# A change to a kernel

A Trainium2 kernel in Tile. Each change is traced through the code before it is run; then its result is given, and at the end why.

## The inputs

From the reference program:

~~~python
D_MODEL = 1024
BATCH = 1
SEQ = 256
DEPTH = 1
HEAD_DIM = 64
MOBA_HEADS = 8
NSA_HEADS = 8
NSA_GROUPS = 2
NSA_HPG = NSA_HEADS // NSA_GROUPS
N_HEADS_TOTAL = MOBA_HEADS + NSA_HEADS
MOBA_WIDTH = MOBA_HEADS * HEAD_DIM
NSA_WIDTH = NSA_HEADS * HEAD_DIM
NSA_KV_WIDTH = NSA_GROUPS * HEAD_DIM
MOBA_BLOCK = 256
MOBA_TOPK = 3
CMP_LEN = 32
CMP_STRIDE = 16
CMP_HIDDEN = 256
SEL_BLOCK = 64
SEL_TOPN = 16
WINDOW = 512
NUM_BUCKETS = 32
MAX_DISTANCE = 1024
Q_CHUNK = 64
EPS = 1e-6
NEG = -1e30
BIG = 1e30
SPLIT_SIZES = (MOBA_WIDTH, MOBA_WIDTH, MOBA_WIDTH, MOBA_WIDTH, NSA_WIDTH, NSA_KV_WIDTH, NSA_KV_WIDTH, NSA_KV_WIDTH, NSA_KV_WIDTH, NSA_KV_WIDTH, NSA_KV_WIDTH, 3 * NSA_HEADS, NSA_WIDTH, 2 * D_MODEL)
IN_WIDTH = sum(SPLIT_SIZES)
DEPTH_2 = 2
GRID_W = 64
CTX_LEN = 256
N_Q_HEADS = 8
N_KV_HEADS = 2
ATTN_WIDTH = N_Q_HEADS * HEAD_DIM
KV_WIDTH = 2 * N_KV_HEADS * HEAD_DIM
CONV_CH = D_MODEL - ATTN_WIDTH
CONF_K = 31
ROPE_AXIS_DIM = HEAD_DIM // 2
Q_BLOCK = 128
def setup_inputs(seed=0):
    out = dict(first_inputs(seed))
    for name, value in second_inputs(seed + 1).items():
        if name != "x":
            out[name + "_2"] = value
    for name, value in third_inputs(seed + 2).items():
        if name != "x":
            out[name + "_3"] = value
    return out
def setup_inputs(seed=0):
    import zlib
    import numpy as np
    out = dict(_drawn_inputs(seed))
    spreads = {}
    factors = {'q_norm_a': 2.928,
     'k_norm_a': 3.3,
     'q_norm_b': 4.051,
     'k_norm_cmp': 5.12,
     'k_norm_sel': 4.935,
     'k_norm_win': 4.574,
     'cmp_pos_k': 5.923,
     'cmp_pos_v': 2.68,
     'ev_q_g_2': 8.0,
     'ev_k_g_2': 8.0,
     'ev_ln_b_2': 4.265,
     'mem_norm_3': 8.0,
     'gla_gate_b_3': 3.329,
     'gla_out_norm_3': 13.427,
     'mem_qk_norm_3': 8.0,
     'conv_b_3': 2.91}
    for name, (base, spread) in spreads.items():
        noise = np.random.default_rng([zlib.crc32(name.encode()), seed]).standard_normal(out[name].shape)
        drawn = base * np.exp(spread * noise) if base else spread * noise
        out[name] = jnp.asarray(drawn.astype(out[name].dtype))
    for name, factor in factors.items():
        out[name] = (out[name] * factor).astype(out[name].dtype)
    return out
~~~

## The kernel

This version passes the check below. Parts that the changes do not touch are left out, as marked.

~~~python
import math
from contextlib import ExitStack
import numpy as np
import concourse.bass as bass
import concourse.tile as tile
from concourse import mybir
F32 = mybir.dt.float32
F32R = mybir.dt.float32r
I32 = mybir.dt.int32
U32 = mybir.dt.uint32
AF = mybir.ActivationFunctionType
OP = mybir.AluOpType
AX = mybir.AxisListType
PSUM = bass.MemoryType.PSUM
S, D, EPS, NEG = 256, 1024, 1e-6, -1e30
PB = [g * 4 + j for j in range(4) for g in range(2)]
def _cols(a, n):
    return list(range(a, a + n))
def _heads(base, order, width=64):
    return [base + h * width + i for h in order for i in range(width)]
def _plan():
    p = {}
    ga = [_cols(0, 512), _cols(512, 512), _cols(1024, 512), _heads(2048, PB), _cols(2560, 512),
          _cols(3072, 256) + [3328 + h * 3 + b for b in range(3) for h in PB]]
    p["w_in_a"] = ("w_in", 0, None, ga, 4)
    gb = [_cols(1536, 256), _cols(1792, 256), _heads(3352, PB[:4]), _heads(3352, PB[4:])]
    gb += [_cols(3864 + 128 * i, 128) + _cols(4888 + 128 * i, 128) for i in range(8)]
    p["w_in_b"] = ("w_in", 0, None, gb, 8)
    half = [_cols(0, 512), _cols(512, 512)]
    p["br_a"] = ("w_branch_a", 0, None, half, 4)
    p["br_b"] = ("w_branch_b", 0, _heads(0, PB), half, 4)
    p["out1"] = ("w_out", 0, None, half, 4)
    p["ev_q"] = ("ev_w_in_2", 0, None, [_heads(0, PB)], 4)
    p["ev_kv"] = ("ev_w_in_2", 0, None, [_cols(512, 256)], 8)
    p["ev_ug"] = ("ev_w_in_2", 0, None, [_cols(768 + 128 * i, 128) + _cols(1280 + 128 * i, 128) for i in range(4)], 8)
    p["ev_out"] = ("ev_w_out_2", 0, _heads(0, PB) + _cols(512, 512), half, 4)
    sc = []
    for i in range(8):
        sc += _cols(1024 + 128 * i, 128) + _cols(2048 + 128 * i, 128) + _cols(128 * i, 128)
    p["sc_in"] = ("sc_w_in_2", 0, None, [sc[256 * i:256 * i + 256] for i in range(12)], 8)
# ... lines 41 to 53 stand in the diff
    return p
_ROWS = {"w_branch_a": 512, "w_branch_b": 512, "w_down_3": 2816}
PLAN = _plan()
def _offsets():
    off, at = {}, 0
    for key, (name, l, rows, groups, nk) in PLAN.items():
        kt = _ROWS.get(name, 1024) // 128
        off[key] = []
        for g in groups:
            ch = []
            for k0 in range(0, kt, nk):
                n = min(nk, kt - k0)
                ch.append((at, k0, n, len(g)))
                at += 128 * n * len(g)
            off[key].append(ch)
    return off, at
OFF, DENSE_SIZE = _offsets()
def _pack_dense(inp):
    flat = np.empty(DENSE_SIZE, np.float32)
    for key, (name, l, rows, groups, nk) in PLAN.items():
        w = inp[name][l]
        if rows is not None:
            w = w[np.array(rows)]
# ... lines 77 to 82 left out
class Cols:
    def __init__(self):
        self.at, self.n, self.parts = {}, 0, []
    def add(self, name, a):
        a = np.asarray(a, np.float32)
        a = a.reshape(a.shape[0], -1)
        self.at[name] = (self.n, a.shape[1], a.shape[0])
        self.parts.append(a)
        self.n += a.shape[1]
    def array(self):
        out = np.zeros((128, self.n), np.float32)
        for (at, w, r), a in zip(self.at.values(), self.parts):
# ... lines 95 to 120 left out
    line = np.zeros((32, 384))
# ... lines 122 to 178 left out
    line = np.zeros((32, 384))
# ... lines 180 to 185 left out
    same = (p[:, None] // 64) == (p[None, :] // 64)
# ... lines 187 to 190 left out
RING_A, RING_B, MORE, SPLITS = 4, 3, 7, 3
PS_BUFS = {"acc": 3, "o": 1, "gen": 3}
def PACE(n):
    return 0 if n < 2 else 2
HOLD = 8
class Parts:
    def __init__(self, pool, tag, dt, per=2):
        self.pool, self.tag, self.dt, self.per, self.tiles = pool, tag, dt, per, {}
    def part(self, j):
        if j not in self.tiles:
            self.tiles[j] = self.pool.tile([128, self.per, S], self.dt, tag=f"{self.tag}{j}", name=self.tag, bufs=1)
        return self.tiles[j]
    def __getitem__(self, at):
        return self.part(at[1] // self.per)[(slice(None), at[1] % self.per) + tuple(at[2:])]
class Later:
    def __init__(self, parts, k0):
        self.parts, self.k0 = parts, k0
    def __getitem__(self, at):
        return self.parts[(at[0], at[1] + self.k0) + tuple(at[2:])]
class Kern:
    def __init__(self, tc, ctx, a, tabs):
        self.tc, self.nc, self.ctx, self.a, self.tabs = tc, tc.nc, ctx, a, tabs
        self.base = ctx.enter_context(tc.tile_pool(name="base", bufs=1))
        self.sm = ctx.enter_context(tc.tile_pool(name="small", bufs=2))
        self.sp = ctx.enter_context(tc.tile_pool(name="split", bufs=SPLITS))
        self.ps = ctx.enter_context(tc.tile_pool(name="psum", bufs=1, space=PSUM))
        ring = ctx.enter_context(tc.tile_pool(name="ring", bufs=RING_A))
        self.rings, self.turn = [(ring, RING_A)], 0
        self.gens, self.gturn = [(self.ps, PS_BUFS["gen"])], 0
        self.fill, self.nsplit, self.nslab, self.loads = None, 0, 0, []
        self.tab = {}
        self.load_table("t0")
        self.x = self.base.tile([128, 2, D], F32, name="x")
        for i in range(2):
            self.nc.sync.dma_start(self.x[:, i], a["x"][128 * i:128 * i + 128])
        self.ident, self.flip = self.t("ident"), self.t("flip")
        self.ones = self.base.tile([128, 128], F32, name="ones")
        self.nc.vector.memset(self.ones, 1.0)
# ... lines 229 to 232 left out
        for k, (at, w, r) in self.tabs[name].at.items():
# ... lines 234 to 243 left out
        at = self.gturn % sum(c for _, c in self.gens)
# ... lines 245 to 252 left out
        at = self.turn % sum(c for _, c in self.rings)
# ... lines 254 to 258 left out
    def step(self, n=1):
        for _ in range(n):
            if self.fill is not None and next(self.fill, 0) == 0:
# ... lines 262 to 281 left out
    def across(self, col, pool, name):
        n = col.shape[-1]
        if pool is None:
# ... lines 285 to 292 left out
    def split(self, hi, lo, src, scale=1.0, eng=None):
        if scale == 1.0:
            self.nc.scalar.copy(hi, src)
            (eng or self.nc.vector).tensor_tensor(lo, src, hi.bitcast(F32), op=OP.subtract)
        else:
            self.nc.scalar.activation(hi, src, AF.Copy, scale=scale)
            self.nc.vector.scalar_tensor_tensor(lo, src, scale, hi.bitcast(F32), op0=OP.mult, op1=OP.subtract)
    def weights(self, key, g, chunks=None, by=None):
        for at, k0, nk, width in (OFF[key][g] if chunks is None else [OFF[key][g][c] for c in chunks]):
# ... lines 302 to 304 left out
            self.loads.append(self.nc.sync.dma_start(w, src))
            w = w.rearrange("p (k c) -> p k c", c=width)
            if by is not None:
                self.nc.gpsimd.tensor_tensor(w, w, by[:, None, :].to_broadcast([128, nk, width]), op=OP.mult)
            step = min(nk, 1024 // width)
            for k in range(0, nk, step):
# ... lines 311 to 314 left out
                self.split(wh, wl, w[:, k:k + m], eng=self.nc.gpsimd if self.nsplit % 3 == 0 else None)
# ... lines 316 to 323 left out
    def rows(self, key, g, xs, nkt, evac, ps=None, chunks=None, by=None):
        width = OFF[key][g][0][3]
        if ps is None:
            ps = [self.acc(f"{key}{i}") for i in range(2)]
        xh, xl = xs
        for k0, nk, width, wh, wl in self.weights(key, g, chunks, by):
            for i, p in enumerate(ps):
                ts = slice(128 * i, 128 * i + 128)
                for k in range(nk):
                    kt = k0 + k
                    self.mm3(p[:, :width], xh[:, kt, ts], xl[:, kt, ts], wh[:, k], wl[:, k], kt == 0, kt == nkt - 1)
        if evac is not None:
            for i, p in enumerate(ps):
                evac(i, p[:, :width])
    def columns(self, key, g, xs, nkt, evac, m=128):
        width = OFF[key][g][0][3]
        ps = [self.acc(f"{key}{i}") for i in range(width // m)]
        xh, xl = xs
        for k0, nk, width, wh, wl in self.weights(key, g):
            for i, p in enumerate(ps):
                for k in range(nk):
                    kt = k0 + k
                    c = slice(i * m, i * m + m)
                    self.mm3(p[:m, :S], wh[:, k, c], wl[:, k, c], xh[:, kt], xl[:, kt], kt == 0, kt == nkt - 1)
        for i, p in enumerate(ps):
            evac(i, p[:m, :S])
    def residual(self, key, xs, nkt, mrow=None, pool=None, hook=None, gain=None):
        nc = self.nc
        ns = self.norm_state(gain=gain, fp=pool)
        def evac(g):
            def f(i, p):
                c = slice(512 * g, 512 * g + 512)
                nc.vector.tensor_tensor(self.x[:, i, c], self.x[:, i, c], p, op=OP.add)
                if i == 1:
                    self.norm_half(ns, self.x, g)
                    if hook is not None and g == 1:
# ... lines 360 to 363 left out
        if nch == 2:
            ps = self.four(key)
            ps = [ps[:2], ps[2:]]
            for c in range(2):
                for g in range(2):
                    by = None if mrow is None else mrow[:, 512 * g:512 * g + 512]
                    self.rows(key, g, xs, nkt, evac(g) if c else None, ps[g], [c], by)
        else:
            for g in range(2):
                self.rows(key, g, xs, nkt, evac(g))
        return ns
    def high(self):
        return self.base.tile([128, 8, S], F32R, tag="xh", name="xh")
    def low(self, pool=None, tag="xl", dt=F32R):
        return Parts(pool or self.base, tag, dt)
    def norm_state(self, pool=None, tag="xl", gain=None, fp=None, n=2):
        ns = {"ss": self.sm.tile([128, 2, n], F32, name=f"ss{n}"), "at": (pool, tag), "gain": gain, "fp": fp, "xh": None}
        if gain is None:
            ns["xt"] = self.low(pool, tag, F32)
        return ns
    def norm_half(self, ns, x, g):
        self.norm_part(ns, x, g, 512)
    def norm_part(self, ns, x, g, w):
        nc = self.nc
        x = x if isinstance(x, list) else [x[:, 0], x[:, 1]]
        if ns["gain"] is not None and g == 0:
            if ns["xh"] is None:
                ns["xh"] = self.high()
            ns["xl"] = self.low(*ns["at"])
        ps = [self.gen("nt") for _ in range(w // 256)]
        for t in range(2):
            j = self.sm.tile([128, 512], F32, tag="sq", name="sq", bufs=1)[:, :w]
            nc.scalar.activation(j, x[t][:, w * g:w * g + w], AF.Square, scale=1.0 / 32, accum_out=ns["ss"][:, t, g:g + 1])
            for k in range(w // 128):
                c = w * g + 128 * k
                nc.tensor.transpose(ps[k // 2][:, k % 2 * S + 128 * t:k % 2 * S + 128 * t + 128], x[t][:, c:c + 128], self.ident)
        for i, p in enumerate(ps):
            k = w * g // 128 + 2 * i
            if ns["gain"] is None:
                src = p.rearrange("p (k s) -> p k s", s=S)
                if i == 0:
                    nc.vector.tensor_copy(ns["xt"].part(k // 2), src)
                else:
                    nc.scalar.copy(ns["xt"].part(k // 2), src)
            else:
# ... lines 409 to 411 left out
                self.split(ns["xh"][:, k:k + 2], ns["xl"].part(k // 2), f)
# ... lines 413 to 421 left out
    def norm_columns(self, ns, gain, shift, xh, pool):
        nc = self.nc
        xl = self.low(*ns["at"])
        xh = self.high() if xh is None else xh
        r = self.across(self.norm_rstd(ns), pool, "ndiag")
        for j in range(4):
            f = pool.tile([128, 2, S], F32, tag="nf", name="nf", bufs=2)
# ... lines 429 to 431 left out
            if shift is None:
                self.split(xh[:, 2 * j:2 * j + 2], xl.part(j), f)
            else:
                for i in range(2):
                    k = 2 * j + i
                    s = shift[:, k:k + 1]
                    nc.scalar.activation(xh[:, k], f[:, i], AF.Identity, bias=s)
                    nc.vector.scalar_tensor_tensor(xl[:, k], f[:, i], s, xh[:, k].bitcast(F32), op0=OP.add, op1=OP.subtract)
        return xh, xl
    def head_rstd(self, x, heads, dim, pool):
        n = 2 * heads
        sq = pool.tile([128, 2, heads * dim], F32, tag="hsq", name="hsq", bufs=1)
# ... lines 444 to 452 left out
    def turn_rows(self, out, rows, ncol, scale=None, flip=False):
        nc = self.nc
        for c in range(0, ncol, 2):
            m = min(2, ncol - c)
            p = self.gen("tr")
            for j in range(m):
                for t in range(2):
                    o, r = p[:, j * S + 128 * t:j * S + 128 * t + 128], rows[:, t, 128 * (c + j):128 * (c + j) + 128]
# ... lines 461 to 465 left out
            if scale is None:
# ... lines 467 to 469 left out
    def causal_probs(self, pool, q, k, bias):
# ... lines 471 to 474 left out
        for i in range(2):
            nc.tensor.matmul(p[i][:, 128:384], q[i][:, 128:], k[i], start=True, stop=True)
        res = []
        for i in range(2):
            l = pool.tile([128, 384], F32, tag="l", name="l")
            e = pool.tile([128, 384], F32, tag="e", name="e", bufs=3)
            m = self.small(2, f"amax{i}")
            s = self.small(2, f"asum{i}")
            for j, (c, b) in enumerate(((slice(0, 128), bias[i][:, 128:]), (slice(128, 384), bias[i]))):
                nc.vector.tensor_tensor_reduce(out=l[:, c], in0=p[i][:, c], in1=b, scale=-1.0, scalar=3e38, op0=OP.add,
                                               op1=OP.min, accum_out=m[:, j:j + 1])
# ... lines 486 to 497 stand in the diff
        nc = self.nc
        w = 128 * nk
        pt = [pool.tile([128, nk, S], F32, tag=f"fpt{nk}{h}", name="fpt", bufs=1) for h in range(2)]
        hs = [slice(0, 64), slice(64, 128)]
        for tt in range(2):
            p = [self.gen("fsc") for _ in range(2)]
            for h in range(2):
                nc.tensor.matmul(p[h][:, :w], q[hs[h], 128 * tt:128 * tt + 128], kk[hs[h]], start=True, stop=True)
            for h in range(2):
                m, s = self.small(1, "fmax"), self.small(1, "fsum")
                nc.vector.tensor_reduce(m, p[h][:, :w], axis=AX.X, op=OP.max, negate=True)
# ... lines 509 to 516 left out
                nc.scalar.copy(pt[h][:, :, 128 * tt:128 * tt + 128], q2[:, :w].rearrange("p (i s) -> p i s", i=nk))
        for i in range(nk):
            for h in range(2):
                nc.tensor.matmul(o[hs[h]], v(i, h), pt[h][:, i], start=i == 0, stop=i == nk - 1, tile_position=(0, 64 * h))
    def toeplitz(self, out, rel, line, nh, masked):
# ... lines 522 to 524 left out
        with self.tc.tile_pool(name="toep", bufs=1) as pool:
# ... lines 526 to 533 left out
def block1(k):
    nc, tc, a = k.nc, k.tc, k.a
    ns = k.norm_state()
    for g in range(2):
        k.norm_half(ns, k.x, g)
    with ExitStack() as cx:
        pl = cx.enter_context(tc.tile_pool(name="b1", bufs=1))
        at = cx.enter_context(tc.tile_pool(name="b1at", bufs=2))
        k.load_table("t1", pl)
        t = k.t
        with tc.tile_pool(name="b1n", bufs=1) as np_:
# ... lines 545 to 548 left out
        ea = ey.enter_context(tc.tile_pool(name="b1ea", bufs=1))
# ... lines 550 to 552 left out
        yh = pl.tile([128, 8, S], F32R, name="yh")
        uz, yl = Parts(pl, "yl", F32, 1), Parts(pl, "yl", F32R, 1)
# ... lines 555 to 563 left out
        def row_group(g, out):
            def evac(i, p):
                nc.scalar.copy(out[:, i, :p.shape[-1]], p)
            k.rows("w_in_a", g, xs, 8, evac)
        def heads(rows, n, outs, flip=False):
            r = k.head_rstd(rows, n, 64, ea)
            qn = ea.tile([128, 2, 512], F32, tag="hsq", name="qn")[:, :, :64 * n]
            k.scale_heads(qn, rows, r, 64)
            for out, s, c, m in outs:
                k.turn_rows(out, qn[:, :, 128 * c:128 * (c + m)], m, s, flip)
        def raw():
            return ea.tile([128, 2, 512], F32, tag="raw", name="raw", bufs=2)
        cm = {}
        def compress():
# ... lines 578 to 600 left out
            for half in range(2):
                for i, nm in enumerate(("cmp_w1_k", "cmp_w1_v")):
                    w = k.slab(2048)
                    nc.sync.dma_start(w.rearrange("p (l f) -> p l f", f=256),
                                      a[nm][1024 * half:1024 * half + 1024].rearrange("(l p) f -> p l f", p=128))
                    for l in range(8):
                        lp = 8 * half + l
# ... lines 608 to 638 left out
            kn = ea.tile([32, 2, 64], F32, name="cmp_kn")
            for g in range(2):
                nc.vector.tensor_scalar(kn[:, g], kv[:32], r[:32], t("cmp_kmask")[:, g:g + 1], op0=OP.mult, op1=OP.mult)
            p = k.gen("cmp_k")
            nc.tensor.transpose(p[:, :32], kn.rearrange("p g d -> p (g d)"), k.ident[:32, :32])
# ... lines 644 to 651 left out
        def cmp_probs():
# ... lines 653 to 664 left out
            nc.vector.tensor_tensor(lf, lf, m[:, :, None].to_broadcast([128, 16, 16]), op=OP.subtract)
# ... lines 666 to 680 left out
            pt = pl.tile([128, 256], F32, name="cmp_ptt")
            nc.scalar.copy(pt, p[:, :256])
            cm["p"] = pt
        def finish(o, i):
            y = at.tile([128, S], F32, tag="y", name="y")
            nc.vector.scalar_tensor_tensor(y, o[:, :S], 0.5, uz[:, i], op0=OP.mult, op1=OP.mult)
            k.split(yh[:, i], yl[:, i], y)
        def probs(q, kk, b, g=(None, None)):
            pts = []
            for (e, s), gi in zip(k.causal_probs(at, q, kk, b), g):
                r = k.small(2, "arec")
                nc.vector.reciprocal(r, s)
                if gi is not None:
# ... lines 694 to 696 left out
                pts.append(k.turn_probs(at, e))
# ... lines 698 to 709 left out
        def moba(j):
            o = k.bank("o", "o")
            pts = probs([qta[h, j] for h in halves], [kta[h, j] for h in halves], [bias[:, 2 * j + i] for i in range(2)])
            pv(o, va, [128 * j, 128 * j + 64], pts, True, True)
            finish(o, j)
        def nsa(j):
            o = k.bank("o", "o")
            nc.tensor.matmul(o[:, :S], cm["v"].rearrange("p (j g) d -> p j (g d)", g=2)[:, j], cm["p"], start=True, stop=False)
            for w in range(2):
                pts = probs([qtb[h, j] for h in halves], [ksw[h, w] for h in halves],
                            [bias[:, 8 + 2 * j + i] for i in range(2)], [gate[:, :, 1 + w, 2 * j + i] for i in range(2)])
                pv(o, vsw[:, w], [0, 64], pts, False, w == 1)
            finish(o, 4 + j)
# ... lines 723 to 734 left out
        qb = raw()
# ... lines 736 to 744 left out
        heads(qb, 8, [(qtb, qs[:, 1:2], 0, 4)], True)
        heads(g4[:, :, 256:384], 2, [(ksw[:, 0:1], t("k_norm_sel"), 0, 1)])
        heads(g5[:, :, 0:128], 2, [(ksw[:, 1:2], t("k_norm_win"), 0, 1)])
# ... lines 748 to 750 left out
        qa, ka = raw(), raw()
# ... lines 752 to 757 left out
        heads(qa, 8, [(qta, qs[:, 0:1], 0, 4)], True)
        heads(ka, 8, [(kta, t("k_norm_a"), 0, 4)])
# ... lines 760 to 769 left out
        br, xh, xl = {}, k.high(), k.low()
        for g in range(2):
# ... lines 772 to 775 left out
            def evac_b(i, p):
# ... lines 777 to 779 left out
                k.split(xh[:, 4 * g + i], xl[:, 4 * g + i], m, 0.5)
            k.columns("br_a", g, (yh[:, 0:4], yl), 4, evac_a)
            k.columns("br_b", g, (yh[:, 4:8], Later(yl, 4)), 4, evac_b)
        k.step(99)
        return k.residual("out1", (xh, xl), 8)
class Ada:
    def __init__(self, k, pool):
        self.k, self.pool = k, pool
        nc, t, pl = k.nc, k.t, k.base
        k.load_table("ta")
        cc = t("cc")
        s = pl.tile([128, 16], F32, name="ada_s")
        self.st = pl.tile([128, 8, 32], F32, name="ada_st")
        nc.gpsimd.memset(self.st, 0.0)
        nc.scalar.activation(s, cc, AF.Tanh, scale=0.5)
        nc.vector.scalar_tensor_tensor(s, s, 1.0, cc, op0=OP.add, op1=OP.mult)
        nc.vector.tensor_scalar(self.st[:, :, 0:2], s.rearrange("p (k v) -> p k v", v=2), 0.5, None, op0=OP.mult)
        self.mc = [pl.tile([128, 6, 8, 2], F32, name=f"ada_m{l}") for l in range(2)]
    def steps(self):
        k, nc = self.k, self.k.nc
        for l in range(2):
            for j in range(3):
                p = self.pool.tile([128, 512], F32, tag="ada", name="ada")
                for kt in range(8):
# ... lines 804 to 808 left out
                    if kt == 7:
                        self.finish(l, j, p)
                    yield 1
    def finish(self, l, j, p):
        k, nc = self.k, self.k.nc
        ms = k.sm.tile([128, 512], F32, tag="sq", name="ada_ms", bufs=1)
        nc.scalar.copy(ms, p)
        q = k.gen("ada_t")
        for i in range(4):
            nc.tensor.transpose(q[:, 128 * i:128 * i + 128], ms[:, 128 * i:128 * i + 128], k.ident)
        qv = q.rearrange("p (i c) -> p i c", i=4)
        b = k.t(f"ada_b{l}").rearrange("p (m k) -> p m k", m=6)
        for c in range(4):
            m, h = 2 * j + c // 2, slice(4 * (c % 2), 4 * (c % 2) + 4)
            nc.vector.tensor_tensor(self.mc[l][:, m, h, :], qv[:, :, 32 * c:32 * c + 2],
                                    b[:, m, h, None].to_broadcast([128, 4, 2]), op=OP.add)
# ... lines 825 to 844 left out
def block2(k, ada, ns):
    nc, tc = k.nc, k.tc
    with ExitStack() as cx:
        pl = cx.enter_context(tc.tile_pool(name="b2", bufs=1))
        ring = cx.enter_context(tc.tile_pool(name="ring2", bufs=RING_B))
        k.rings.append((ring, RING_B))
# ... lines 851 to 866 left out
        return fin.finish()
class Cut:
    def __init__(self, room, bufs=1, **most):
        self.room, self.bufs, self.most, self.tags = [list(r) for r in room], bufs, most, {}
    def tile(self, shape, dt=F32, tag=None, name=None, bufs=None):
        n = math.prod(shape[1:])
        at = self.tags.setdefault(tag or name, [[], 0])
        while len(at[0]) < (bufs or self.bufs):
            m = self.most.get(tag or name, n)
            r = next(r for r in self.room if 2048 - r[1] >= m)
            at[0].append((r[0], r[1]))
            r[1] += m
        at[1] += 1
        w, c = at[0][at[1] % len(at[0])]
        a = w[:, c:c + n]
        names = [f"d{i}" for i in range(len(shape) - 1)]
        return a.rearrange(f"p ({' '.join(names)}) -> p {' '.join(names)}", **dict(zip(names, shape[1:]))) if len(names) > 1 else a
def even_mixer(k, ada, ns, bp, more):
    nc, tc, t = k.nc, k.tc, k.t
    with ExitStack() as cx:
# ... lines 887 to 895 left out
        cp = Cut([(w[1], 1664), (w[2], 1152), (w[3], 0), (w[5], 0), (w[6], 0)], hsq=1024)
        atp = Cut([(w[5], 0), (w[6], 0)], 2)
        yh = pl.tile([128, 8, S], F32R, name="ev_yh")
# ... lines 899 to 903 left out
        def gated(g):
            box = []
            def evac(i, p):
                if i == 0:
                    box.append(p)
# ... lines 909 to 934 left out
        def attend(j):
            o = k.bank("o", "ev_o")
            k.full_attention(atp, o[:, :S], qt[:, j], kt_, lambda i, h: v[:, i, 64 * h:64 * h + 64], 4)
            k.split(yh[:, j], yl[:, j], o[:, :S])
# ... lines 939 to 947 left out
        k.rows("ev_kv", 0, xs, 8, lambda i, p: nc.scalar.copy(kvr[:, i], p))
        k.rows("ev_q", 0, xs, 8, lambda i, p: nc.scalar.copy(qr[:, i], p))
# ... lines 950 to 954 left out
        cs = k.norm_columns(cs, *ada.gains(0, "norm10", 0, 1), yh, cp)
        kvc = cp.tile([128, 2, 256], F32, name="kvc")
        k.rows("ev_kv", 0, cs, 8, lambda i, p: nc.scalar.copy(kvc[:, i], p))
        yl = k.low(pl, "ev_yl")
        r = k.head_rstd(kvc[:, :, :128], 2, 64, cp)
        kn = cp.tile([128, 2, 128], F32, name="kn")
        k.scale_heads(kn, kvc[:, :, :128], r, 64)
        k.turn_rows(kt_[:, None, :256], kn, 1, t("ev_kgc"))
# ... lines 963 to 965 left out
        for rows, nh, gain, sc, out in ((kvr[:, :, :128], 2, "ev_kg", 1.0, kt_[:, None, 256:]), (qr, 8, "ev_qg", 0.125, qt)):
            w = 64 * nh
            r = k.head_rstd(rows, nh, 64, cp)
            n = cp.tile([128, 2, 512], F32, tag="evn", name="evn")[:, :, :w]
            k.scale_heads(n, rows, r, 64)
# ... lines 971 to 976 left out
            m = cp.tile([128, 2, 8, 32], F32, tag="nf", name="evm", bufs=2)[:, :, :nh]
            for half in range(2):
                x1, x2 = (nv[:, :, :, 32 * h:32 * h + 32] for h in (half, 1 - half))
                oh = o[:, :, :, 32 * half:32 * half + 32]
                b1, b2 = (tb[:, 2 * half + i, :, None, :].to_broadcast([128, 2, nh, 32]) for i in (0, 1))
                nc.vector.tensor_tensor(oh, x1, b1, op=OP.mult)
                nc.gpsimd.tensor_tensor(m, x2, b2, op=OP.mult)
                nc.vector.tensor_tensor(oh, oh, m, op=OP.add if half else OP.subtract)
            k.turn_rows(out, o.rearrange("p t h d -> p t (h d)"), nh // 2)
        at = cx.enter_context(tc.tile_pool(name="evat", bufs=2))
# ... lines 987 to 1004 left out
        sq = [at.tile([128, 2, S], F32, tag="nf", name="ev_sq") for _ in range(2)]
        for g in range(4):
            nc.vector.tensor_tensor(cv[:, g], cv[:, g], mu, op=OP.subtract)
# ... lines 1008 to 1013 left out
        for g in range(4):
# ... lines 1015 to 1020 left out
            k.split(yh[:, 4 + g], yl[:, 4 + g], y, 0.5)
        return k.residual("ev_out", (yh, yl), 8, mrow, at, route.half), route
def short_conv(k, ada, ns, bp, mrow, last):
    nc, tc, t = k.nc, k.tc, k.t
    with ExitStack() as cx:
        pl = cx.enter_context(tc.tile_pool(name="sc", bufs=1))
        at = cx.enter_context(tc.tile_pool(name="scat", bufs=3))
# ... lines 1028 to 1030 left out
        yh = pl.tile([128, 8, S], F32R, name="sc_yh")
        yl = pl.tile([128, 8, S], F32R, name="sc_yl")
        w = t("sc_cw").rearrange("p (c k) -> p c k", k=3)
        st = {}
        for g in range(12):
            def evac(i, p):
# ... lines 1037 to 1049 left out
                else:
                    y = st["y"]
                    nc.vector.tensor_tensor(y, y, p, op=OP.mult)
                    k.split(yh[:, ch], yl[:, ch], y)
            k.columns("sc_in", g, xs, 8, evac)
        return k.residual("sc_out", (yh, yl), 8, mrow, at, route.half), route
class Route:
    def __init__(self, k, ada, l, pool):
        nc = k.nc
        self.k, self.p = k, None
        self.g2 = ada.gains(l, f"norm2{l}", 3)
        wr = k.t(f"w_r{l}").rearrange("p (k e) -> p k e", e=16)
        self.wg = pool.tile([128, 2, 8, 16], F32, tag="wg", name="wg")
        for i in range(2):
            nc.vector.tensor_tensor(self.wg[:, i], wr, self.g2[i][:, :, None].to_broadcast([128, 8, 16]), op=OP.mult)
        p = k.gen("rshift")
        for kt in range(8):
            nc.tensor.matmul(p[:, :16], k.ones, self.wg[:, 1, kt], start=kt == 0, stop=kt == 7)
        self.shift = pool.tile([128, 16], F32, tag="rsh", name="rsh")
        nc.vector.tensor_copy(self.shift, p[:, :16])
    def half(self, ns, g):
# ... lines 1071 to 1076 left out
def moe(k, ada, l, ns, route, bp, more, after, hold):
    nc, tc, t, a = k.nc, k.tc, k.t, k.a
    with ExitStack() as cx:
# ... lines 1080 to 1085 left out
        sp = lambda: [k.sp.tile([128, 1024], F32, tag=z, name=z) for z in ("wh", "wl")]
        ring = lambda: [k.slab(2048)]
        mo = lambda: [more.tile([128, 2048], F32, tag="more", name="more")]
        xw = lambda: [k.base.tile([128, 2048], F32, tag="xh", name="xw")]
        xv = lambda: [k.base.tile([128, 512], F32, tag=f"xl{j}", name="xv", bufs=1) for j in range(4)]
        places = [ring] * 3 + [xw] + [mo] * MORE + [ring] * (RING_A + RING_B - 3) + [sp] * SPLITS + [xv]
        turn = [0]
        def place(src, free=()):
# ... lines 1094 to 1098 left out
            for j, w in enumerate(ts):
                at, m = size * j, min(f, size)
                w = w.rearrange("p (k f) -> p k f", f=m)
                with tc.issue_after(hold.ins) if hold is not None else ExitStack():
                    nc.sync.dma_start(w, src[:, at // f:at // f + size // m, at % f:at % f + m])
            return lambda at, n: ts[at // size][:, at % size:at % size + n]
        def part(out, name, e, h, lhs):
            w = place(a[name][l, e, 256 * h:256 * h + 256].rearrange("(k p) f -> p k f", p=128))
            for kk in range(2):
                kt = 2 * h + kk
                for c in range(4):
                    nc.tensor.matmul(out[32 * c:32 * c + 32], lhs(kt), w(1024 * kk + 256 * c, 256), start=kt == 0, stop=kt == 7, tile_position=(0, 32 * c))
        def product(out, name, e, lhs):
            for h in range(4):
                part(out, name, e, h, lhs)
        chosen = lambda e: lambda kt: xst[kt // 2][:, kt % 2, 32 * e:32 * e + 32]
        with tc.tile_pool(name="route", bufs=1) as rp:
# ... lines 1116 to 1163 left out
            for j in range(4):
                c = slice(256 * j, 256 * j + 256)
                f = rp.tile([128, 2, 256], F32, tag="xf", name="xf", bufs=2)
                xr.append(pl.tile([128, 2, 2, 256], F32R, tag=f"xst{j}", name="xr"))
# ... lines 1168 to 1170 left out
                nc.gpsimd.tensor_tensor(xr[j][:, 1], f, xr[j][:, 0].bitcast(F32), op=OP.subtract)
            gu = k.gen("gu")
            for j in range(5):
# ... lines 1174 to 1185 left out
                if j > 0:
                    part(gu[:, 0:256], "moe_w_gate_2", 0, j - 1, chosen(0))
        wk = cx.enter_context(tc.tile_pool(name="moew", bufs=2))
        mq = wk.tile([128, 256], F32, name="moe_mq", bufs=1)
        mb = wk.tile([128, D], F32, name="moe_mb", bufs=1)
        yacc = k.four("y")
        for e in range(16):
            if e == 0:
                ada.quarters(l, 5, mq)
# ... lines 1195 to 1215 left out
            if e < 15:
# ... lines 1217 to 1219 left out
                nc.vector.scalar_tensor_tensor(y, dn[:, :256], gcol[:, e:e + 1], mq, op0=OP.mult, op1=OP.mult)
# ... lines 1221 to 1253 left out
class FinalNorm:
    def __init__(self, k):
        self.k = k
        self.ss = k.sm.tile([128, 2, 4], F32, name="fss")
    def start(self, room):
        k = self.k
        self.g, pool = room[0], Cut([(room[1], 0)], 2)
        src = k.a["final_g_2"]
        k.nc.gpsimd.dma_start(self.g, bass.AP(tensor=src.tensor, offset=src.offset, ap=[[0, 128], [1, D]]))
        self.ns = k.norm_state(gain=k.t("attn_norm0"), fp=pool, n=4)
        return self.part
    def part(self, h):
        k, c = self.k, slice(256 * h, 256 * h + 256)
        for i in range(2):
            j = k.sm.tile([128, 512], F32, tag="sq", name="sq", bufs=1)[:, :256]
            k.nc.scalar.activation(j, k.x[:, i, c], AF.Square, scale=1.0 / 32, accum_out=self.ss[:, i, h:h + 1])
        k.nc.vector.tensor_tensor(k.x[:, :, c], k.x[:, :, c], self.g[:, None, c].to_broadcast([128, 2, 256]), op=OP.mult)
        k.norm_part(self.ns, k.x, h, 256)
    def finish(self):
        k, nc = self.k, self.k.nc
        r1 = k.base.tile([128, 2], F32, name="fin_r1")
        r2 = k.base.tile([128, 2], F32, name="fin_r2")
        nc.vector.tensor_copy(r1, k.norm_rstd({"ss": self.ss}))
        v = k.small(2, "fin_v")
        nc.vector.tensor_reduce(v, self.ns["ss"], axis=AX.X, op=OP.add)
        nc.vector.tensor_tensor(v, v, r1, op=OP.mult)
        nc.vector.tensor_tensor(v, v, r1, op=OP.mult)
        nc.vector.tensor_scalar(v, v, EPS, None, op0=OP.add)
        nc.vector.tensor_tensor(r2, k.newton(v, 2), r1, op=OP.mult)
        return self.ns, r1, r2
class Memory:
    def __init__(self, pool):
        self.kt = [pool.tile([128, 2, S], F32, name=f"mem_kt{l}") for l in range(2)]
        self.v = [pool.tile([128, 2, 256], F32, name=f"mem_v{l}") for l in range(2)]
def memory(k, l, mem, mp, at):
    nc, t = k.nc, k.t
    if l == 0:
        mem.rows = mp.tile([128, 2, D], F32, name="memr")
        for i in range(2):
            nc.sync.dma_start(mem.rows[:, i], k.a["mem"][128 * i:128 * i + 128])
    rows = mem.rows
    ns = k.norm_state(gain=t(f"mem_norm{l}"), fp=mp)
    for g in range(2):
        k.norm_half(ns, rows, g)
    rs = mp.tile([128, 2], F32, name="mem_rs")
    nc.vector.tensor_copy(rs, k.norm_rstd(ns))
    kr = mp.tile([128, 2, 256], F32, name="mem_kr")
    def evac(i, p):
        nc.scalar.activation(kr[:, i], p[:, :256], AF.Copy, scale=rs[:, i:i + 1])
# ... lines 1303 to 1309 stand in the diff
    nc, tc, t = k.nc, k.tc, k.t
    with ExitStack() as cx:
        pl = cx.enter_context(tc.tile_pool(name="b3", bufs=1))
        k.load_table("t3", pl)
        ns, r1, r2 = ns
        for l in range(2):
            with ExitStack() as ly:
                yp = ly.enter_context(tc.tile_pool(name="mixy", bufs=1))
                yh = yp.tile([128, 8, S], F32R, name="yh")
                yl = yp.tile([128, 8, S], F32R, name="yl")
                xs = ns["xh"], ns["xl"]
                if l == 0:
                    diff_mixer(k, xs, r1, r2, mem, yh, yl)
                else:
                    rs = pl.tile([128, 2], F32, name="rs")
                    nc.vector.tensor_copy(rs, k.norm_rstd(ns))
# ... lines 1326 to 1345 stand in the diff
    with ExitStack() as cx:
        pl = cx.enter_context(tc.tile_pool(name="df", bufs=1))
        qt = pl.tile([128, 6, S], F32, name="dqt")
        kt_ = pl.tile([128, 6, S], F32, name="dkt")
        v = pl.tile([128, 2, 768], F32, name="dv")
        mq = pl.tile([128, 2, 256], F32, name="dmq")
        oa = pl.tile([128, 2, 768], F32, name="doa")
        def rows(g, *outs):
            def evac(i, p):
                for a0, n, dst, d0 in outs:
                    nc.scalar.activation(dst[:, i, d0:d0 + n], p[:, a0:a0 + n], AF.Copy, scale=rs[:, i:i + 1])
            k.rows("diff", g, xs, 8, evac)
        at = cx.enter_context(tc.tile_pool(name="dfat", bufs=2))
        def dr():
            return at.tile([128, 2, 512], F32, tag="dr", name="dqr", bufs=2)
        raw = [dr()]
        rows(0, (0, 512, raw[0], 0))
# ... lines 1363 to 1372 left out
        nc.scalar.activation(ls, ls, AF.Exp)
        lam = pl.tile([128, 1], F32, name="lam")
        nc.vector.scalar_tensor_tensor(lam, ls[:, 0:1], lam0, ls[:, 1:2], op0=OP.add, op1=OP.subtract)
        og = pl.tile([128, 1], F32, name="diff_og")
        nc.vector.tensor_scalar(og, t("diff_out"), 1.0 - lam0, None, op0=OP.mult)
        qg = pl.tile([128, 1], F32, name="diff_qg")
        nc.vector.tensor_scalar(qg, t("diff_q"), 0.125, None, op0=OP.mult)
        mp = cx.enter_context(tc.tile_pool(name="memory", bufs=1))
        def heads(src, h0, n):
            r = k.head_rstd(src, 4 * n, 64, at)
            nm = at.tile([128, 2, 512], F32, tag="hsq", name="dn", bufs=1)[:, :, :256 * n]
# ... lines 1384 to 1389 stand in the diff
            r = [k.small(2, f"dr{m}") for m in range(2)]
# ... lines 1391 to 1435 stand in the diff
    with ExitStack() as cx:
        pl = cx.enter_context(tc.tile_pool(name="gl", bufs=1))
        mq = pl.tile([128, 2, 272], F32, name="gmq")
        v = pl.tile([128, 2, 768], F32, name="gv")
        u = pl.tile([128, 2, 768], F32, name="gu_")
        q = pl.tile([96, 4, S], F32, name="gq")
        kk = pl.tile([96, 4, S], F32, name="gk")
        k.rows("gla_a", 3, xs, 8, lambda i, p: nc.scalar.activation(mq[:, i], p, AF.Copy, scale=rs[:, i:i + 1]))
        rr = pl.tile([128, S], F32, name="grr")
        with tc.tile_pool(name="glg", bufs=1) as gp:
            nc.scalar.copy(rr, k.across(rs, gp, "ndiag"))
            p = k.gen("glt")
            for i in range(2):
                nc.tensor.transpose(p[:16, 128 * i:128 * i + 128], mq[:, i, 256:272], k.ident)
# ... lines 1450 to 1461 left out
            nc.vector.scalar_tensor_tensor(z, z, 0.0, b, op0=OP.min, op1=OP.subtract)
# ... lines 1463 to 1479 left out
        nc.vector.tensor_tensor(kdv, gv_[:, :, 63:64].to_broadcast([96, 16, 64]), gv_, op=OP.subtract)
# ... lines 1481 to 1488 left out
        with tc.tile_pool(name="glr", bufs=2) as rp:
# ... lines 1490 to 1500 left out
            for g_ in range(3):
                k.rows("gla_a", g_, xs, 8, evac(g_))
        at = cx.enter_context(tc.tile_pool(name="glat", bufs=2))
# ... lines 1504 to 1527 left out
        for tt in range(2):
            ts = slice(128 * tt, 128 * tt + 128)
            for hp in range(2):
                po = k.bank("o", "go")
                for h in (2 * hp, 2 * hp + 1):
# ... lines 1533 to 1535 left out
                    sT = at.tile([128, 128], F32, name="gsT")
                    nc.gpsimd.memset(sT, 0.0)
                    nc.vector.copy_predicated(sT, t("past").bitcast(U32), p[:, 0:128])
                    nc.vector.copy_predicated(sT, t("future").bitcast(U32), p[:, 128:256])
                    o = po[:, 192 * (h % 2):192 * (h % 2) + 192]
                    for hf in range(2):
                        n = 2 * tt + hf
                        ps_ = slice(64 * hf, 64 * hf + 64)
                        nc.tensor.matmul(o[ps_], sT[:, ps_], v[:, tt, 192 * h:192 * h + 192], start=True, stop=n == 0,
                                         tile_position=(0, 64 * hf))
                        if n:
# ... lines 1547 to 1553 stand in the diff
        og = pl.tile([128, 6], F32, name="gog")
        nc.vector.tensor_scalar(og, t("gla_out"), 0.5, None, op0=OP.mult)
        for c in range(6):
            f = at.tile([128, 1, S], F32, name="gof")
            k.turn_rows(f, oa[:, :, 128 * c:128 * c + 128], 1, og[:, c:c + 1])
            k.split(yh[:, c:c + 1], yl[:, c:c + 1], f)
def conv_ffn(k, l, ns, mem):
    nc, tc, t = k.nc, k.tc, k.t
    with ExitStack() as cx:
        pl = cx.enter_context(tc.tile_pool(name="ff", bufs=1))
        at = cx.enter_context(tc.tile_pool(name="ffat", bufs=2))
# ... lines 1565 to 1569 left out
        for g in range(22):
            st = []
            def evac(i, p):
# ... lines 1573 to 1577 left out
                st.append(y)
                if i == 1:
# ... lines 1580 to 1583 left out
                    k.split(hh[:, g], hl[:, g], h, 0.5)
            k.columns(f"up{l}", g, xs, 8, evac)
        ns = k.residual(f"down{l}", (hh, hl), 22, None, at, None, t("attn_norm1") if l == 0 else None)
        return ns
def build(tc, a, out, tabs):
    with ExitStack() as cx:
        k = Kern(tc, cx, a, tabs)
        with tc.tile_pool(name="adaps", bufs=1, space=PSUM) as ap:
# ... lines 1592 to 1594 left out
        k.gens.append((cx.enter_context(tc.tile_pool(name="psum2", bufs=1, space=PSUM)), 1))
        ns = block2(k, ada, ns)
        block3(k, ns, Memory(cx.enter_context(tc.tile_pool(name="memkv", bufs=1))))
        for i in range(2):
            k.nc.scalar.dma_start(out[128 * i:128 * i + 128], k.x[:, i])
def kernel(**inputs):
# ... lines 1601 to 1604 left out
    arrays = {"wd": _pack_dense(inp), "x": inp["x"][0], "ctx": inp["ctx_2"][0], "mem": inp["mem_3"][0],
# ... lines 1606 to 1618 left out
~~~

## The check

Each version is built for the chip and then run in the instruction-level simulator with its race detector on. The run must end, and the outputs must be finite and agree with the reference within bounds. A version can fail by a data race, a semaphore race, a deadlock, NaN or inf, wrong values, a read of memory that it has not written, or a refusal by the build. The simulator fills memory that was never written with NaN and refuses most reads of bytes that still belong to an earlier tile. Tile gives a tile its slot at its first write; tiles of one tag take their slots in the order in which the code first writes them, while other ready work may be reordered; a deadlock over slots is found when the kernel is built.

## Change 1, to the kernel above

~~~diff
--- before.py
+++ after.py
@@ -41,13 +41,11 @@
     p["sc_out"] = ("sc_w_out_2", 0, None, half, 4)
     for l in range(2):
         p[f"mkv{l}"] = ("w_mem_kv_3", l, None, [_cols(0, 512)], 4)
-        p[f"out3{l}"] = ("w_out_3", l, None, half, 4)
+        p[f"out3{l}"] = ("w_out_3", l, None if l else _cols(0, 256) + _cols(768, 256) + _cols(256, 512), half, 4)
         p[f"up{l}"] = ("w_up_3", l, None, [_cols(128 * i, 128) + _cols(2816 + 128 * i, 128) for i in range(22)], 8)
         p[f"down{l}"] = ("w_down_3", l, None, half, 4)
-    p["diff"] = ("w_in_diff_3", 0, None, [_cols(0, 256) + _cols(768, 256), _cols(1536, 256) + _cols(2304, 256),
-                                          _cols(256, 256) + _cols(1024, 256),
-                                          _cols(1792, 256) + _cols(512, 128) + _cols(1280, 128),
-                                          _cols(640, 128) + _cols(1408, 128) + _cols(2048, 256)], 4)
+    two = lambda h: _cols(128 * h, 256) + _cols(768 + 128 * h, 256)
+    p["diff"] = ("w_in_diff_3", 0, None, [two(0), two(2), two(4), _cols(2304, 256) + _cols(1536, 256), _cols(1792, 512)], 4)
     p["gla_a"] = ("w_in_gla_3", 0, None, [_cols(768, 512), _cols(1280, 512), _cols(1792, 512),
                                           _cols(2320, 256) + _cols(2304, 16)], 4)
     p["gla_b"] = ("w_in_gla_3", 0, None, [_cols(0, 192), _cols(384, 192), _cols(192, 192), _cols(576, 192)], 8)
@@ -486,12 +484,12 @@
                 nc.scalar.activation(e[:, c], l[:, c], AF.Exp, bias=m[:, j:j + 1], scale=-1.0, accum_out=s[:, j:j + 1])
             res.append((e, s))
         return res
-    def turn_probs(self, pool, e):
+    def turn_probs(self, pool, e, bufs=None):
         nc = self.nc
         p = self.gen("pt")
         for i in range(3):
             nc.tensor.matmul(p[:, 128 * i:128 * i + 128], e[:, 128 * i:128 * i + 128], self.flip, start=True, stop=True)
-        pt = pool.tile([128, 384], F32, tag="pt", name="ptt")
+        pt = pool.tile([128, 384], F32, tag="pt", name="ptt", bufs=bufs)
         nc.scalar.copy(pt, p[:, :384])
         return pt
     def full_attention(self, pool, o, q, kk, v, nk):
@@ -1303,7 +1301,7 @@
         nc.scalar.activation(mem.v[l][:, i], p[:, 256:], AF.Copy, scale=rs[:, i:i + 1])
     k.rows(f"mkv{l}", 0, (ns["xh"], ns["xl"]), 8, evac)
     r = k.head_rstd(kr, 4, 64, at)
-    kn = mp.tile([128, 2, 256], F32, name="mem_kn")
+    kn = at.tile([128, 2, 512], F32, tag="hsq", name="mem_kn", bufs=1)[:, :, :256]
     k.scale_heads(kn, kr, r, 64)
     k.turn_rows(mem.kt[l], kn, 2, t(f"mem_k{l}"))
 def block3(k, ns, mem):
@@ -1326,20 +1324,20 @@
                     gla_mixer(k, xs, rs, mem, yh, yl)
                 ns = k.residual(f"out3{l}", (yh, yl), 8)
             ns = conv_ffn(k, l, ns, mem)
-def cross_attention(k, l, mem, q, yh, yl, at):
+def cross_attention(k, l, mem, q, yh, yl, y0, at):
     nc, t = k.nc, k.t
     kt_, v = mem.kt[l], mem.v[l]
     g = k.small(1, "cq")
     nc.vector.tensor_scalar(g, t(f"mem_q{l}"), 0.125, None, op0=OP.mult)
     r = k.head_rstd(q, 4, 64, at)
-    qn = at.tile([128, 2, 256], F32, name="cqn", bufs=1)
+    qn = at.tile([128, 2, 256], F32, tag="hsq", name="cqn", bufs=1)
     k.scale_heads(qn, q, r, 64)
     qt = at.tile([128, 2, S], F32, name="cqt", bufs=1)
     k.turn_rows(qt, qn, 2, g)
     for j in range(2):
         o = k.bank("o", "cr_o")
         k.full_attention(at, o[:, :S], qt[:, j], kt_[:, j], lambda i, h: v[:, i, 128 * j + 64 * h:128 * j + 64 * h + 64], 2)
-        k.split(yh[:, 6 + j], yl[:, 6 + j], o[:, :S])
+        k.split(yh[:, y0 + j], yl[:, y0 + j], o[:, :S])
 def diff_mixer(k, xs, r1, rs, mem, yh, yl):
     nc, tc, t = k.nc, k.tc, k.t
     lam0 = 0.8 - 0.6 * math.exp(-0.3 * 0)
@@ -1384,6 +1382,7 @@
             k.scale_heads(nm, src, r, 64)
             k.turn_rows(qt[:, h0:h0 + n], nm[:, :, :128 * n], n, qg, True)
             k.turn_rows(kt_[:, h0:h0 + n], nm[:, :, 128 * n:], n, t("diff_k"), False)
+        probs = {}
         def attend(h):
             hs = (slice(0, 64), slice(64, 128))
             e, s = zip(*k.causal_probs(at, [qt[m, h] for m in hs], [kt_[m, h] for m in hs], [bias[:, h], bias[:, h]]))
@@ -1391,45 +1390,48 @@
             for m in range(2):
                 nc.vector.reciprocal(r[m], s[m])
             nc.vector.tensor_scalar(r[1], r[1], lam, None, op0=OP.mult)
-            w = at.tile([128, 384], F32, tag="dw", name="dw")
             for i, c in enumerate((slice(0, 128), slice(128, 384))):
                 nc.vector.tensor_scalar(e[1][:, c], e[1][:, c], r[1][:, i:i + 1], None, op0=OP.mult)
-                nc.vector.scalar_tensor_tensor(w[:, c], e[0][:, c], r[0][:, i:i + 1], e[1][:, c], op0=OP.mult, op1=OP.subtract)
-            pt = k.turn_probs(at, w)
+                nc.vector.scalar_tensor_tensor(e[0][:, c], e[0][:, c], r[0][:, i:i + 1], e[1][:, c], op0=OP.mult, op1=OP.subtract)
+            probs[h] = k.turn_probs(at, e[0], 6)
+        def values(h):
+            pt = probs[h]
             o = k.bank("o", "do")
             c = slice(128 * h, 128 * h + 128)
             nc.tensor.matmul(o[:, 0:128], pt[:, 0:128], v[:, 0, c], start=True, stop=True)
             nc.tensor.matmul(o[:, 128:256], pt[:, 128:256], v[:, 0, c], start=True, stop=False)
             nc.tensor.matmul(o[:, 128:256], pt[:, 256:], v[:, 1, c], start=False, stop=True)
             nc.scalar.copy(oa[:, :, c], o[:, :256].rearrange("p (t d) -> p t d", t=2))
-        def finish(h0, n):
+        def finish(h0, n, y0):
             c = slice(128 * h0, 128 * (h0 + n))
             r = k.head_rstd(oa[:, :, c], n, 128, at)
             k.scale_heads(oa[:, :, c], oa[:, :, c], r, 128)
             f = at.tile([128, 4, S], F32, tag="hsq", name="dof", bufs=1)[:, :n]
             k.turn_rows(f, oa[:, :, c], n, og)
-            k.split(yh[:, h0:h0 + n], yl[:, h0:h0 + n], f)
+            k.split(yh[:, y0:y0 + n], yl[:, y0:y0 + n], f)
         heads(raw[0], 0, 2)
-        rows(1, (0, 256, v, 0), (256, 256, mq, 0))
         raw.append(dr())
-        rows(2, (0, 512, raw[1], 0))
+        rows(1, (0, 512, raw[1], 0))
         attend(0)
         attend(1)
         heads(raw[1], 2, 2)
         raw.append(dr())
-        rows(3, (0, 256, v, 256), (256, 256, raw[2], 0))
-        heads(raw[2][:, :, :256], 4, 1)
+        rows(2, (0, 512, raw[2], 0))
         attend(2)
-        raw.append(dr())
-        rows(4, (0, 256, raw[3], 0), (256, 256, v, 512))
         attend(3)
-        heads(raw[3][:, :, :256], 5, 1)
+        heads(raw[2], 4, 2)
+        memory(k, 0, mem, mp, at)
+        rows(3, (0, 256, mq, 0), (256, 256, v, 0))
         attend(4)
-        memory(k, 0, mem, mp, at)
-        finish(0, 4)
-        cross_attention(k, 0, mem, mq, yh, yl, at)
         attend(5)
-        finish(4, 2)
+        cross_attention(k, 0, mem, mq, yh, yl, 2, at)
+        values(0)
+        values(1)
+        finish(0, 2, 0)
+        rows(4, (0, 512, v, 256))
+        for h in range(2, 6):
+            values(h)
+        finish(2, 4, 4)
         memory(k, 1, mem, mp, at)
 def gla_mixer(k, xs, rs, mem, yh, yl):
     nc, tc, t = k.nc, k.tc, k.t
@@ -1547,7 +1549,7 @@
                             nc.tensor.matmul(o[ps_], qe[:, h, 64 * n:64 * n + 64], st[n - 1][:, h],
                                              start=False, stop=True, tile_position=(0, 64 * hf))
                 nc.scalar.copy(oa[:, tt, 384 * hp:384 * hp + 384], po[:, :384])
-        cross_attention(k, 1, mem, mq[:, :, :256], yh, yl, at)
+        cross_attention(k, 1, mem, mq[:, :, :256], yh, yl, 6, at)
         r = k.head_rstd(oa, 4, 192, at)
         k.scale_heads(oa, oa, r, 192)
         nc.vector.tensor_tensor(oa, oa, u, op=OP.mult)
~~~

### Trace

1. Hunks in order.
 - `_plan`: `out3{l}` gets a row order for l=0, and the `diff` column groups are reordered.
 - `turn_probs`: gains `bufs`, tag `pt`.
 - `memory`: `mem_kn` moves from `mp` to `at`, tag `hsq`.
 - `cross_attention`: gains `y0`, and `cqn` takes tag `hsq`.
 - `diff_mixer.attend`: drops `dw`, combines into `e[0]` and keeps six `pt` tiles in `probs`. A new `values(h)` does the value products, and `finish` gains `y0`.
 - Driver: three q/k groups come first, then `memory(k, 0, ...)`, then `rows(3)`, and later `rows(4)`.
 - `gla_mixer`: passes `y0=6`.

2. Columns. `two(0)` is q 0..255 with k 768..1023, `two(2)` is q 256..511 with k 1024..1279, and `two(4)` is q 512..767 with k 1280..1535. Group 3 is 2304..2559 (mq) then 1536..1791 (v of heads 0 and 1). Group 4 is 1792..2303 (v of heads 2 to 5). `rows(3, (0, 256, mq, 0), (256, 256, v, 0))` and `rows(4, (0, 512, v, 256))` put these at v 0:256 and 256:768. The columns agree.

3. Output rows. `finish(0, 2, 0)` fills yh 0..1, `cross_attention(..., 2, at)` fills 2..3, and `finish(2, 4, 4)` fills 4..7. The packed rows are 0..255, 768..1023, 256..767, the same order. For l=1 the value `None` keeps the old order, and `y0=6` keeps cross attention at 6..7. Closed.

4. `heads(raw[2], 4, 2)`: `nm` has 512 columns, the first 256 for q and the rest for k, going to `qt[:, 4:6]` and `kt_[:, 4:6]`. `dr` has two slots. raw[2] reuses the slot of raw[0], whose last reader, `heads(raw[0], 0, 2)`, comes earlier in the code. Closed.

5. Does combining into `e[0]` in place overwrite something still needed? The instruction reads `e[0][:, c]` and `e[1][:, c]` and writes the same `e[0][:, c]`, element for element, both inputs in SBUF and starting at partition 0. `turn_probs` reads `e[0]` afterwards. With `bufs=3`, attend(0) takes two slots, and attend(1) takes the third and then one that attend(0) has released. That reuse waits only for instructions of attend(0), which are earlier. Closed.

6. Tag `pt`: six tiles of 384 fp32, one per head, six slots. None needs a slot back before its `values(h)`. Space in the phase: `pt` grows 4 x 1536 = 6144 bytes, `dw` gives back 3072, `cqn` 2048 and `mem_kn` 2048, so the sum falls by 1024 bytes. The `hsq` slot is already 4096 bytes through `dn` and `dof`.

7. Tag `hsq` with one slot: in `memory`, `head_rstd(kr, ...)` uses it for `sq`, then `kn` takes it, read by `turn_rows`. `r` is passed on as a separate value. `cqn` follows the same sequence. Each successor waits only for earlier readers, as far as the printed lines show; lines 444 to 452 are left out.

8. Who holds the projection input while the moved `memory(k, 0, ...)` runs? `block3` sets `xs = ns["xh"], ns["xl"]` from `FinalNorm.finish`. `FinalNorm.start` makes `self.ns = k.norm_state(gain=..., fp=pool, n=4)`, so `at` is `(None, "xl")` and `xh` is None. `norm_part` then runs `ns["xh"] = self.high()` and `ns["xl"] = self.low(*ns["at"])`. `high()` is `self.base.tile([128, 8, S], F32R, tag="xh", name="xh")` in a pool with `bufs=1`. `low` goes to `Parts(self.base, "xl", ...)`, each part with `bufs=1`. So xs sits in the only slot of `xh` and of `xl0`..`xl3`.

9. `memory` does `ns = k.norm_state(gain=t(f"mem_norm{l}"), fp=mp)` and calls `norm_half` for g=0, which again calls `self.high()` and `self.low(None, "xl")`. These are new tiles of the same one-slot tags. Their first write, `self.split(ns["xh"][:, k:k + 2], ...)`, needs the old xs tile released, meaning after its last accessor.

10. Where is that last accessor? Before the change `rows(4, ...)` stood ahead of `memory(k, 0, ...)`, so every read of xs came first. Now `rows(3)` and `rows(4)` both call `k.rows("diff", g, xs, 8, evac)` after it. The release of xs therefore depends on matmuls that follow `memory` in the code.

11. Could reordering pull `rows(3)` and `rows(4)` ahead, since their data do not depend on `memory`? Test through shared slots. `mkv0` has width 512 and nk 4: two chunks, `step = min(4, 1024 // 512) = 2`, so two split pairs per chunk and four in all. The split pool has `SPLITS` = 3. Pairs 1 to 3 of mkv can be written from weights alone, but their matmuls need the memory `xh`. Pair 4 needs pair 1's slot, which is free only after those matmuls. The pairs of `rows(3)` come after pair 4 in the tag's first-write order. The exact tile lines, 311 to 314, are left out, but the tag names `wh`, `wl` appear in `sp` of `moe`, and `SPLITS` in its `places`.

12. The cycle in full: memory's `xh` waits for release of xs; that waits for the matmuls of `rows(3)` and `rows(4)`; those wait for `wh`/`wl` behind mkv's fourth pair; that waits for mkv's first matmuls; those read memory's `xh`. Nothing in the loop can move. The accumulators point the same way: `PS_BUFS["acc"]` is 3, mkv takes two and holds them until its matmuls end, and `rows(3)` wants two more.

13. Could this show up as a read of another tile's data instead? A slot passes on only after the earlier tile's accessors, `rows(4)` included, have finished, so the slot is never handed over early. The result is a slot wait without end, which the build finds.

14. The remaining places: `cross_attention` follows `rows(3)` and `memory(k, 0, ...)`, so mq and `mem.kt[0]` have writers. `values(0)` and `values(1)` follow `rows(3)`, and `values(2..5)` follow `rows(4)`. The second `memory` call stands after `rows(4)`.

15. Weighed: layout, space and in-place arithmetic hold. The one-slot `xh`/`xl` tags, asked for by `memory` while later `rows` calls still read xs, form a cycle on every schedule. The forecast is a deadlock over slots, reported while the kernel is built.

Verdict before the run: it deadlocks (chance of passing: 4 in 100).

### Result

The version deadlocked.

~~~text
DeadlockException: Deadlock detected!
Tile w_12367 (needed by I-12368, InstDMACopy from kernel.py::303) is waiting for a slot of tag 'w' (without tag= or offset=, a tile's tag is its name) of pool 'ring' (bufs=4); all of that tag's slots are held by w_11910, w_11980, w_12014, w_12333.
Tile wh_11928 (needed by I-11930, InstTensorCopy from kernel.py::293) is waiting for a slot of tag 'wh' (without tag= or offset=, a tile's tag is its name) of pool 'split' (bufs=3); all of that tag's slots are held by wh_11878, wh_11894, wh_11912.
Tile mem_rs_12515 (needed by I-12534, InstTensorCopy from kernel.py::1297) is waiting for a slot of tag 'mem_rs' (without tag= or offset=, a tile's tag is its name) of pool 'memory' (bufs=1); all of that tag's slots are held by mem_rs_11853.
Tile xh_11800 (needed by I-11819, InstTensorCopy from kernel.py::293) is waiting for a slot of tag 'xh' (without tag= or offset=, a tile's tag is its name) of pool 'base' (bufs=1); all of that tag's slots are held by xh_11103.
Tile nf_11841 (needed by I-11842, InstActivation from kernel.py::408) is waiting for a slot of tag 'nf' (without tag= or offset=, a tile's tag is its name) of pool 'memory' (bufs=2); all of that tag's slots are held by nf_11815, nf_11821.
If the tiles on a line above must be live at the same time, raise bufs= for their tag or give some of them another tag.
  line 1617, in kernel: with tile.TileContext(nc, schedule_with_timeline_sim=True) as tc:
~~~

## Trying a fix

Step 12 found this fault: `xh_11800` waits for the one slot held by `xh_11103`, and `wh_11928` for `wh_11878`, `wh_11894` and `wh_11912`. The repair must put `memory(k, 0, ...)` after `rows(4, ...)`, with `cross_attention` still behind it.

~~~diff
--- before.py
+++ after.py
@@ -1421,13 +1421,13 @@
         attend(3)
         heads(raw[2], 4, 2)
-        memory(k, 0, mem, mp, at)
         rows(3, (0, 256, mq, 0), (256, 256, v, 0))
         attend(4)
         attend(5)
-        cross_attention(k, 0, mem, mq, yh, yl, 2, at)
         values(0)
         values(1)
         finish(0, 2, 0)
         rows(4, (0, 512, v, 256))
+        memory(k, 0, mem, mp, at)
+        cross_attention(k, 0, mem, mq, yh, yl, 2, at)
         for h in range(2, 6):
             values(h)
~~~

All five `rows` calls now read `xs` before `memory` asks for `xh` and `xl`, so the release no longer depends on later work. `mq`, `mem.kt[0]` and `mem.v[0]` are written before `cross_attention`. No tile or slot is added: `pt` still holds six tiles in six slots, and each `hsq` tile ends before its successor is needed. The packed row order is untouched. The remaining risk is a numerical or slot fault that the deadlock hid in the left-out lines. Chance of passing: 91 in 100.

The patched version passed the check.

The run confirms that the order closes no slot cycle and that values stay within bounds; the patched version was not run on a chip. The patch cures the fault. It gives up the early place of `memory` and `cross_attention`. "The repair must put" is too strong: separate storage for the memory's split input, such as the still unwritten `yh` and `yl`, would also break the cycle. The `hsq` claim rested on left-out lines.

## Why change 1 failed

The rule, from the check's terms and the code: a one-slot tag passes on only after the old tile's last reader, even when that reader stands later in the code. Before the change `rows(4, ...)` stood before `memory(k, 0, ...)`, so every read of `xs` came first.

On a chip. The build stops while the instructions are being ordered, so no program exists and nothing reaches a chip.

The trace in hindsight. Steps 8 to 12 decided it. The message confirms the wait for `xh` and the full `wh` tag, with another pair waiting as step 11 counted. Step 11 rested on the left-out lines of `weights` for the tag names; the message prints `wh`, `split` and `bufs=3`, which settles that. Step 7 rested on the left-out lines of `head_rstd`; the patched version keeps the `hsq` sharing and passes. Step 12 is wrong where it says that mkv takes two accumulators and holds them: a tile gets its slot at its first write, and the matmuls that would write them wait for the memory's `xh`, so they hold none. The message lists no `acc` tile either. Whether the accumulators of `rows(3)` queue behind them by first-write order rests on the left-out lines of `acc`.

To carry over. When a call that allocates from a tag is moved to where all of the tag's slots are in use, here the one slot of `xh`, list every later use of the tiles in those slots. Then check whether those uses can run ahead, or whether they depend on the moved call through its data or by queueing behind it in another tag, here `wh` with three slots.
